# A change to a kernel

A Trainium2 kernel in raw Bass. Each change is traced through the code before it is run; then its result is given, and at the end why.

## The inputs

From the reference program:

~~~python
D_MODEL = 1024
BATCH = 1
SEQ = 256
DEPTH = 2
N_A_LAYERS = DEPTH // 2
N_B_LAYERS = DEPTH - N_A_LAYERS
HEAD_DIM = 64
A_HEADS = D_MODEL // (2 * HEAD_DIM)
A_VDIM = 2 * HEAD_DIM
A_QK_WIDTH = A_HEADS * 2 * HEAD_DIM
A_V_WIDTH = A_HEADS * A_VDIM
B_HEADS = D_MODEL // HEAD_DIM
B_WIDTH = B_HEADS * HEAD_DIM
FFN_HIDDEN = 256 * ((8 * D_MODEL // 3 + 255) // 256)
BLOCK_Q = 128
NUM_BUCKETS = 32
MAX_DISTANCE = 128
N_MOD = 9
EPS = 1e-6
DEPTH_2 = 1
N_MEM = 256
SC_WIDTH = D_MODEL
SC_KERNEL = 3
CF_WIDTH = D_MODEL
CF_KERNEL = 31
XA_HEADS = 4
XA_HEAD_DIM = D_MODEL // XA_HEADS
PEER_HEADS = 8
PEER_NKEYS = 128
PEER_TOPK = 16
PEER_QDIM = 256
PEER_HALF = PEER_QDIM // 2
PEER_EXPERTS = PEER_NKEYS * PEER_NKEYS
PEER_CHUNK = 128
IN_COLS = 3 * SC_WIDTH + 2 * CF_WIDTH + 2 * D_MODEL
_drawn_inputs = setup_inputs
def setup_inputs(seed=0):
    out = dict(first_inputs(seed))
    for name, value in second_inputs(seed + 1).items():
        if name != "x":
            out[name + "_2"] = value
    return out
def setup_inputs(seed=0):
    import zlib
    import numpy as np
    out = dict(_drawn_inputs(seed))
    spreads = {}
    factors = {'norm_g': 3.036,
     'a_lambda': 4.542,
     'a_subln_g': 3.97,
     'kv_ada_b': 3.365,
     'kv_norm_g': 4.913,
     'cf_b_pw1_2': 4.069,
     'cf_conv_b_2': 2.688,
     'cf_ln_g_2': 3.91,
     'cf_ln_b_2': 4.441,
     'cf_b_pw2_2': 3.095,
     'norm_xa_g_2': 8.0,
     'norm_mem_g_2': 7.204,
     'final_norm_g_2': 8.036,
     'norm_peer_g_2': 8.0,
     'peer_u_2': 2.673}
    for name, (base, spread) in spreads.items():
        noise = np.random.default_rng([zlib.crc32(name.encode()), seed]).standard_normal(out[name].shape)
        drawn = base * np.exp(spread * noise) if base else spread * noise
        out[name] = __import__('jax').numpy.asarray(drawn.astype(out[name].dtype))
    for name, factor in factors.items():
        out[name] = (out[name] * factor).astype(out[name].dtype)
    return out
~~~

## The kernel

This version passes the check below. Parts that the changes do not touch are left out, as marked.

~~~python
import math
from contextlib import ExitStack
import numpy as np
import concourse.bass as bass
from concourse import mybir
F32 = mybir.dt.float32
F32R = mybir.dt.float32r
U32 = mybir.dt.uint32
ACT = mybir.ActivationFunctionType
ALU = mybir.AluOpType
AX = mybir.AxisListType
P = 128
D = 1024
DC = D // P
SEQ = 256
TT = SEQ // P
# ... lines 17 to 27 left out
PH, NK, TK = 8, 128, 16
SLOTS_PER_TILE = PH * TK
# ... lines 30 to 38 left out
PAIR = 4 * P
# ... lines 40 to 47 left out
RING = 3
OUT_BANKS = (0, 1, 2, 3, 5, 6)
BANKS = len(OUT_BANKS)
BODY = 6
TILE = DC * 2 * P
# ... lines 53 to 75 left out
LIN = {}
FREE = []
CHUNK_UNIT = []
TILE_UNIT = []
TILE_WIDTH = []
LOW = []
def _plan():
    counts, unit, lows = {"a": 0, "d": 0}, 0, {"v": 0, "p": 0}
# ... lines 84 to 88 left out
    for name, tiles, width, who in _LIN:
        ln = Linear()
        ln.name, ln.tiles, ln.width = name, tiles, width
        ln.tile0, ln.chunk0, ln.unit0 = len(TILE_UNIT), len(FREE), unit
# ... lines 93 to 110 left out
        ln.unit_end, ln.freed_a, ln.freed_d = unit, counts["a"], counts["d"]
        LIN[name] = ln
_plan()
N_TILES = len(TILE_UNIT)
_SETS = ["n0", "n1", "attA", "n2", "n3", "n4", "n5", "attB", "n6", "n8", "cf", "n9", "attX", "n11"]
SET = {name: 8 * k for k, name in enumerate(_SETS)}
ESET = {name: 8 * k for k, name in enumerate(["c3", "merged", "n10"])}
RANK = {n: k for k, n in enumerate([0, 1, 2, 3, 5, 6, N_FINAL, N_MIX, N_MEM, N_XA, N_PEER])}
STEPS = [("A", c) for c in range(DC)] + [("B", c) for c in range(DC)] + [("X", c) for c in range(2)]
# ... lines 120 to 141 stand in the diff
LOW_STEP = {e: sum(LOW[g][0] == e for g in range(BODY)) for e in "vp"}
def summed(q):
    return q + 1 if q < DIRECT else q
def eaten(n):
# ... lines 146 to 148 left out
class Chain:
    def __init__(self, eng, sem):
        self.eng, self.sem, self.n, self.i, self.step = eng, sem, 0, None, 0
    def __call__(self, ins, lag=0):
        ins.then_inc(self.sem, 1)
# ... lines 154 to 157 left out
        self.i, self.step, self.start = i, step, self.n
# ... lines 159 to 164 left out
def build_program(nc, a, out):
    ctx = ExitStack()
    with ctx:
        def sb(name, shape, dt=F32):
            return ctx.enter_context(nc.sbuf_tensor(name, shape, dt))
        def sem(name):
            return ctx.enter_context(nc.semaphore(name))
        arena_at = (nc.sbuf_base + 31) // 32 * 32
        KF = 1024
        RAW_AT, WH_AT, WL_AT = 0, 6 * KF, 12 * KF
        MOD_AT, HH_AT, HL_AT, SQ_AT, KS_AT, VS_AT, X_AT = (18 * KF, 22 * KF, 24 * KF, 26 * KF, 28 * KF, 30 * KF, 32 * KF)
        WORK_AT = 34 * KF
        ARENA = 48 * KF
        sb("arena", [P, ARENA])
        def place(name, at_, n, dt=F32, parts=P):
            assert at_ + n <= ARENA
            return nc.alloc_sbuf_tensor_at(name, [parts, n], dt, offset=arena_at + 4 * at_)
        def three(t, k):
            return t[:, :].rearrange("p (a b) -> p a b", a=k)
# ... lines 184 to 202 stand in the diff
        bias = KS
        EH = three(place("EH", KS_AT, DC * SEQ, F32R), DC)
        VS = three(place("VS", VS_AT, TT * D), TT)
        EL = three(place("EL", VS_AT, DC * SEQ, F32R), DC)
        HTOK = three(place("HTOK", VS_AT, TT * D), TT)
        X = three(place("X", X_AT, DC * SEQ), DC)
        work = place("work", WORK_AT, 14 * KF)
        first = place("first", WORK_AT + 6 * KF, 4 * TILE)
        first_more = place("first_more", HH_AT, 2 * TILE)
        GUH = three(place("GUH", WORK_AT, FC * SEQ, F32R), FC)
        GUL = three(place("GUL", WORK_AT + FC * SEQ, FC * SEQ, F32R), FC)
        mod_acc = sb("mod_acc", [P, 3, PAIR])
# ... lines 215 to 221 left out
        ident = sb("ident", [P, P])
        ones = sb("ones", [P, P])
        mask = sb("mask", [P, SEQ])
        iota16 = sb("iota16", [P, TK])
# ... lines 226 to 244 left out
        def wk(lo, n, *shape):
            v = work[:, lo:lo + n]
            if len(shape) == 2:
                return v.rearrange("p (a b) -> p a b", a=shape[0])
            if len(shape) == 3:
                return v.rearrange("p (a b c) -> p a b c", a=shape[0], b=shape[1])
            return v
        silu = wk(2 * FC * SEQ, 512, 2, SEQ)
        graw = wk(2 * FC * SEQ + 512, 512, 2, SEQ)
        HEADS = A_HEADS // 2
        stg = three(place("stg", VS_AT, HEADS * 512), HEADS)
        T = wk(12288, 2048, DC, SEQ)
# ... lines 257 to 260 left out
        LG = wk(8192, 1024, 2, 2, SEQ)
# ... lines 262 to 268 left out
        U = wk(0, DC * UP, DC, UP)
        CV = wk(2064, DC * VP, DC, VP)
        C3 = wk(4352, 2048, DC, SEQ)
        MEM = C3
        Z = wk(6400, 2048, DC, SEQ)
        SG = wk(8448, 2048, DC, SEQ)
        CG = wk(10496, 2048, DC, SEQ)
        T0 = wk(12544, 512, 2, SEQ)
        T1 = wk(13056, 512, 2, SEQ)
# ... lines 278 to 286 stand in the diff
            v = mod_ring[:, at_mr[0]:at_mr[0] + n]
            at_mr[0] += n
            if dt is not None:
                v = v.bitcast(dt)
            return v if a0 is None else v.rearrange("p (a b) -> p a b", a=a0)
        gfin = mr(D)
        TV = mr(256, 2 * PH)
        TI = mr(256, 2 * PH, U32)
        TIF = mr(256, 2 * PH)
        FV = mr(128, PH)
        FP = mr(128, PH, U32)
        AI = mr(128, None, U32)
        BI = mr(128, None, U32)
        AF = mr(128)
# ... lines 301 to 310 stand in the diff
        ps = ctx.enter_context(nc.psum_tensor("ps", [P, 8, 512], F32))
        ps_norm = ps[:, 4, 0:SEQ]
        ps_mod = ps[:, 7, 0:8]
        ps_direct = ps[:, 6, 0:4]
        ps_s = (ps[:, 5:7, :], ps[:, 2:5:2, :])
        PT_BANK = (7, 3)
        ps_f = ps[0:B_HEADS, 4, 0:SEQ]
        SUBKEY_BANK = (4, 7)
        SUB_BANK = (1, 3, 0, 2)
        bias_line = nc.dram_tensor("bias_line", (A_HEADS, 512), F32).ap()
# ... lines 321 to 329 stand in the diff
        def first_tile(n):
            if n < 4:
                return first[:, n * TILE:(n + 1) * TILE]
            return first_more[:, (n - 4) * TILE:(n - 3) * TILE]
        def f32(ap):
            return ap.bitcast(F32)
        def low_wait(eng, g, i=None):
            e, n = LOW[g]
            eng.wait_ge(low[e], at(i, LOW_STEP[e], n))
# ... lines 339 to 342 left out
        w_loaded = [sem(f"w_loaded{s}") for s in range(RING)]
        hi_ready = sem("hi_ready")
        low = {"v": sem("low_by_vector"), "p": sem("low_by_pool")}
# ... lines 346 to 351 left out
        gfin_loaded = sem("gfin_loaded")
# ... lines 353 to 375 left out
        hl_ready = sem("hl_ready")
# ... lines 377 to 380 left out
        units_done = sem("units_done")
        freed = {"a": sem("freed_by_scalar"), "d": sem("freed_by_vector")}
# ... lines 383 to 407 left out
        tok_turned = sem("tok_turned")
        tok_ready = sem("tok_ready")
        sub_scores = sem("sub_scores")
        s_ready = sem("s_ready")
# ... lines 412 to 418 stand in the diff
        row_loaded = [sem(f"row_loaded{s}") for s in range(ROW_SLOTS)]
        rows_used = {"d": sem("rows_used_by_vector"), "t": sem("rows_used_by_tensor")}
        x_summed = sem("x_summed")
        zeros_ready = sem("zeros_ready")
        sums_done = sem("sums_done")
        y_ready = sem("y_ready")
# ... lines 425 to 428 left out
        def _(sp):
# ... lines 430 to 436 left out
            def tiles(name, t0=0, n=None, i=None):
                ln = LIN[name]
                for t in range(t0, t0 + (ln.tiles if n is None else n)):
                    g = ln.tile0 + t
                    if g >= RING:
                        low_wait(sp, g - RING, i)
                    src = a[name][t] if i is None else a[name][bass.ds(i * BODY + t, 1)].rearrange("a p f -> (a p) f")
                    sp.dma_start(slot(raw, g), src).then_inc(w_loaded[g % RING], 16)
# ... lines 445 to 482 left out
        def _(pool):
# ... lines 484 to 492 left out
            def split(g, i=None):
                if g < N_TILES and LOW[g][0] == "p":
                    pool.wait_ge(hi_ready, at(i, BODY, g + 1))
                    nc.gpsimd.tensor_tensor(slot(w_lo, g), slot(raw, g), f32(slot(w_hi, g)), ALU.subtract
                                            ).then_inc(low["p"], 1)
            def splits(name):
                ln = LIN[name]
                for g in range(ln.tile0, ln.tile0 + ln.tiles):
                    split(g)
# ... lines 502 to 511 left out
            def presum(n, k):
                if 0 < k < PRE:
                    pool.wait_ge(squares_ready, 8 * RANK[n] + k + 1)
                    ins = nc.gpsimd.tensor_tensor(SQ[:, 0, :], SQ[:, 0, :], SQ[:, k, :], ALU.add)
                    if k < PRE - 1:
                        step(ins)
                    else:
                        ins.then_inc(presum_ready, 1)
# ... lines 520 to 522 left out
            def hidden(n, w_in, w_out, nxt):
                def one(j, i=None):
# ... lines 525 to 530 left out
                    nc.gpsimd.tensor_tensor(lo, graw[:, j % 2, :], f32(hi), ALU.subtract).then_inc(hidden_lo, 1)
# ... lines 532 to 540 left out
            pool.sem_inc(hidden_lo, 2)
# ... lines 542 to 546 left out
            pool.wait_ge(units_done, LIN["f10_out"].unit_end)
# ... lines 548 to 555 left out
            lows("n8", T)
            second_lows("c3", C3)
            lows("cf", Z)
            second_lows("merged", SG)
            lows("n9", T)
            presums(N_XA)
            second_lows("n10", T)
# ... lines 563 to 594 stand in the diff
            def freed_wait(q, i):
                if i is None:
                    e, n = FREE[q - BANKS]
                    pe.wait_ge(freed[e], n)
                    return
                e, n = FREE[q - BANKS + 2 * BODY]
                pe.wait_ge(freed[e], i * BODY + (n - BODY))
            def product(out_, whole, split, k0, k1, first, last, left=False):
                for k in range(k0, k1):
                    for n, (u, v_) in enumerate(((0, 0), (0, 1), (1, 0))):
                        ops = (whole(u, k), split(v_, k))
                        ins = mm(out_, ops[1] if left else ops[0], ops[0] if left else ops[1],
# ... lines 607 to 613 left out
            def feat_tile(name, t, i=None, mid=None, new=None):
# ... lines 615 to 619 left out
                src = (EH, EL) if second else (HH, HL)
                if new is not None and t == 0:
                    hi_sem, lo_sem, n0 = (eh_ready, el_ready, ESET[new]) if second else (hh_ready, hl_ready, SET[new])
                    for part in range(2):
                        for m in range(2):
# ... lines 625 to 633 left out
                            if part == 1:
                                last.then_inc(units_done, 1)
# ... lines 636 to 677 left out
            def ffn(f, w_in, w_out, new, nxt, ada):
# ... lines 679 to 690 left out
                for t in range(16):
                    g = lo.tile0 + t
                    tile_wait(g)
                    m, half = t // 2, t % 2
# ... lines 695 to 713 left out
            def attention(kind):
# ... lines 715 to 752 left out
                def values(s):
# ... lines 754 to 764 left out
                    else:
                        for m in range(1 if kind == "A" else 2):
                            f = c * P + m * hw
                            rows = slice(m * hw, m * hw + hw)
# ... lines 769 to 830 left out
            pe.wait_ge(freed["a"], LIN["b_q"].freed_a)
# ... lines 832 to 865 left out
            pe.wait_ge(freed["a"], LIN["x_q"].freed_a)
            pe.wait_ge(freed["d"], LIN["x_v"].freed_d)
            attention("X")
            pe.wait_ge(attn_ready, STEP_END["X"])
            residual("x_o", "attX", N_PEER)
# ... lines 871 to 877 stand in the diff
                    for p_ in range(2):
# ... lines 879 to 906 stand in the diff
                for c in range(2):
                    last = mm(ps[:, 2 * t + c, 0:P], mask[:, 0:P], mask[:, 0:P], start=False, stop=True)
                last.then_inc(sums_done, 1)
        @block.scalar
        def _(act):
            step = Chain(act, act_step)
            f = nc.scalar.activation
            def split(g, i=None):
                if g >= N_TILES:
                    return
                act.wait_ge(w_loaded[g % RING], at(i, 16 * BODY // RING, 16 * (g // RING + 1)))
                if g >= RING:
                    act.wait_ge(units_done, at(i, 2 * BODY, TILE_UNIT[g - RING]))
                f(slot(w_hi, g), slot(raw, g), ACT.Copy).then_inc(hi_ready, 1)
            def preload(func):
                f(act_scratch[:, :], eps[:, :], func)
            def load_mod(n, i=None):
                if n >= 10:
                    act.wait_ge(mod_eaten, at(i, 4, eaten(n - 2)))
                src = a["ada"][n] if i is None else a["ada"][bass.ds(i * 4 + n, 1)].rearrange("a p f -> (a p) f")
                act.dma_start(mod_ring[:, (n % 2) * TILE:(n % 2 + 1) * TILE], src).then_inc(mod_loaded[n % 2], 16)
            def square(n, k, ready=None):
                if ready is not None:
                    act.wait_ge(freed["d"], ready)
                f(SQ[:, k, :], X[:, k, :], ACT.Square).then_inc(squares_ready, 1)
# ... lines 932 to 942 left out
            def norm_root(n):
                act.wait_ge(sumsq_ready, RANK[n] + 1)
                f(root[:, :], ps_norm, ACT.Sqrt, scale=1.0 / D, bias=eps[:, :]).then_inc(root_ready, 1)
            def shift_high(name, n):
                m0 = NORMS[n][1]
                for k in range(DC):
                    act.wait_ge(t_ready, 8 * n + k + 1)
                    f(HH[:, k, :], T[:, k, :], ACT.Identity, bias=mods[:, m0 + k:m0 + k + 1]).then_inc(hh_ready, 1)
            def norm_high(n, second=False):
                for k in range(DC):
                    act.wait_ge(t_ready, 8 * n + k + 1)
                    if second:
                        f(EH[:, k, :], T[:, k, :], ACT.Copy).then_inc(eh_ready, 1)
                    else:
                        f(HH[:, k, :], T[:, k, :], ACT.Copy).then_inc(hh_ready, 1)
            def take(name, q, dst, func=ACT.Copy, **kw):
                q = LIN[name].chunk0 + q
                act.wait_ge(units_done, CHUNK_UNIT[q])
                assert FREE[q][0] == "a"
                f(dst, ps[:, OUT_BANKS[q % BANKS], 0:SEQ], func, **kw).then_inc(freed["a"], 1)
            def bias_part(k):
                half = slice(k // 2 * HEADS, (k // 2 + 1) * HEADS)
# ... lines 965 to 976 left out
            def ffn(n, w_in, w_out, nxt, ada):
                ln = LIN[w_in]
                more = ada is not None
                def slot_(t, i=None):
# ... lines 981 to 988 left out
                    dst = GUH[:, t, :] if i is None else GUH[:, bass.ds(i * BODY + t, 1), :].rearrange("p a n -> p (a n)")
# ... lines 990 to 1173 left out
            for k in range(DC):
                act.wait_ge(centred, k // 4 + 1)
                f(SQ[:, k, :], Z[:, k, :], ACT.Square).then_inc(ln_sq, 1)
            split(LIN["sc_out"].tile0 + 3)
            act.wait_ge(ln_sum, 1)
            f(root[:, :], ps_norm, ACT.Sqrt, scale=1.0 / D, bias=eps[:, :]).then_inc(ln_root, 1)
            act.wait_ge(units_done, LIN["mix_b"].unit_end)
            for k in range(DC):
                act.wait_ge(ln_scaled, k // 4 + 1)
                f(Z[:, k, :], Z[:, k, :], ACT.Silu, scale=col("ln_g", k), bias=col("ln_b", k)).then_inc(ln_ready, 1)
                if k:
                    act.wait_ge(ln_ready, k)
                    f(HH[:, k - 1, :], Z[:, k - 1, :], ACT.Copy).then_inc(hh_ready, 1)
            act.wait_ge(ln_ready, DC)
            f(HH[:, DC - 1, :], Z[:, DC - 1, :], ACT.Copy).then_inc(hh_ready, 1)
            split(LIN["sc_out"].tile0 + 4)
            split(LIN["sc_out"].tile0 + 5)
            def merged_high(k):
                act.wait_ge(freed["d"], FREE[LIN["cf_out"].chunk0 + k][1])
                f(EH[:, k, :], SG[:, k, :], ACT.Copy).then_inc(eh_ready, 1)
            for t in range(4):
                split(LIN["cf_out"].tile0 + t + 2)
                if t == 1:
                    act.wait_ge(mem_loaded, 16)
                    for k in range(DC):
                        f(SQ[:, k, :], MEM[:, k, :], ACT.Square).then_inc(squares_ready, 1)
# ... lines 1200 to 1215 left out
            for t in range(4):
                split(LIN["x_q"].tile0 + t + 2)
                for q in (2 * t, 2 * t + 1):
                    take("x_q", q, QT[:, q, :], scale=(D // 4) ** -0.5)
            attention("X")
            residual("x_o", N_PEER)
            norm_root(N_PEER)
            norm_high(N_PEER)
            def sub_copies(h):
                for t in range(TT):
# ... lines 1226 to 1274 stand in the diff
            v = nc.vector
            def split(g, i=None):
                if g < N_TILES and LOW[g][0] == "v":
                    dve.wait_ge(hi_ready, at(i, BODY, g + 1))
                    v.tensor_tensor(slot(w_lo, g), slot(raw, g), f32(slot(w_hi, g)), ALU.subtract
                                    ).then_inc(low["v"], 1)
            def mod_acc_tile(n, i=None):
# ... lines 1282 to 1292 left out
                for j in range(4):
# ... lines 1294 to 1297 left out
                    if k < 2:
                        ins = v.tensor_scalar(acc, w[:, j, :], c_act[:, k:k + 1], None, ALU.mult)
                    else:
                        ins = v.scalar_tensor_tensor(acc, w[:, j, :], c_act[:, k:k + 1], acc, ALU.mult, ALU.add)
                    if j < 3:
                        step(ins, lag=1)
                    else:
                        ins.then_inc(mod_eaten, 1)
# ... lines 1306 to 1310 left out
            def mod_take(q, i=None):
                dve.wait_ge(modsum_ready, at(i, 2, summed(q)))
                if i is None:
                    dst, b = mods[:, 4 * q:4 * q + 4], col("ada_b", 4 * q, 4)
                else:
                    dst = mods[:, bass.ds(i * 8 + 4 * q, 4)]
                    b = prm[:, bass.ds(i * 8 + (COL["ada_b"] + 4 * q), 4)]
                v.tensor_tensor(dst, ps_mod[:, 0:4], b, ALU.add).then_inc(mods_ready, 1)
            def norm(n, src, name=None, mods_done=None, dst=None):
                g, m0 = NORMS[n]
                dst = T if dst is None else dst
# ... lines 1322 to 1328 left out
                def low(k):
# ... lines 1330 to 1339 left out
            def take(name, q, op):
                q = LIN[name].chunk0 + q
                dve.wait_ge(units_done, CHUNK_UNIT[q])
                assert FREE[q][0] == "d"
                op(ps[:, OUT_BANKS[q % BANKS], 0:SEQ]).then_inc(freed["d"], 1)
            def ffn(n, w_in, w_out, gate0, ada):
                ln = LIN[w_in]
                more = ada is not None
                def slot_(t, i=None):
# ... lines 1349 to 1540 left out
            def taps(c, k0, k1):
                for k in range(k0, k1):
# ... lines 1543 to 1548 left out
                    else:
                        ins = v.scalar_tensor_tensor(dst, x, w31, dst, ALU.mult, ALU.add)
# ... lines 1551 to 1619 left out
            def post(ins):
                ins.then_inc(dve_step, 1)
                step.n += 1
                return step.n
            def upto(mark):
                dve.wait_ge(dve_step, mark)
            def head_best(t, h):
                hps = (2 * h, 2 * h + 1)
                s_, ca, ca2 = S[t], CA[:, h % 2, :], CA2[:, h % 2, :]
                dve.wait_ge(s_ready, 2 * h + t + 1)
                upto(step.n - 2)
                top = [post(v.max(TV[:, hp, 0:8], s_[:, hp, :])) for hp in hps]
                yield
                cut = []
                for hp, m in zip(hps, top):
                    upto(m)
                    post(v.max_index(TI[:, hp, 0:8], TV[:, hp, 0:8], s_[:, hp, :]))
                    cut.append(post(v.match_replace(S2[:, hp, :], TV[:, hp, 0:8], s_[:, hp, :], -3.0e38)))
                    yield
                top = []
                for hp, m in zip(hps, cut):
                    upto(m)
                    top.append(post(v.max(TV[:, hp, 8:16], S2[:, hp, :])))
                yield
                for hp, m in zip(hps, top):
                    upto(m)
                    post(v.max_index(TI[:, hp, 8:16], TV[:, hp, 8:16], S2[:, hp, :]))
                yield
                pair = [P, TK, TK]
                m = post(v.tensor_tensor(ca.rearrange("p (a b) -> p a b", a=TK),
                                         TV[:, 2 * h, :].unsqueeze(2).broadcast_to(pair),
                                         TV[:, 2 * h + 1, :].unsqueeze(1).broadcast_to(pair), ALU.add))
                yield
                upto(m)
                m = post(v.max(FV[:, h, 0:8], ca))
                yield
                upto(m)
                post(v.max_index(FP[:, h, 0:8], FV[:, h, 0:8], ca))
                m = post(v.match_replace(ca2, FV[:, h, 0:8], ca, -3.0e38))
                yield
                upto(m)
                m = post(v.max(FV[:, h, 8:16], ca2))
                yield
# ... lines 1663 to 1683 stand in the diff
                    upto(m)
                    marks.append(post(v.tensor_copy(dst[:, cs], src[:, cs])))
                yield
# ... lines 1687 to 1764 stand in the diff
                for c in range(2):
                    cs = slice(c * 512, (c + 1) * 512)
# ... lines 1767 to 1803 stand in the diff
    n = np.maximum(rel, 0)
    exact = NB // 2
    large = exact + (np.log(np.maximum(n, 1).astype(np.float32) / exact) / math.log(MAX_DISTANCE / exact)
                     * (NB - exact)).astype(np.int32)
# ... lines 1808 to 1810 left out
def kernel(**inputs):
# ... lines 1812 to 1816 left out
    cat = _np.concatenate
# ... lines 1818 to 1849 left out
    a["prm"] = cat([
# ... lines 1851 to 1855 left out
        x["fgate_w"].reshape(DC, P, B_HEADS).transpose(1, 0, 2).reshape(P, -1)], axis=1)
    a["xT"] = x["x"][0].reshape(SEQ, DC, P).transpose(2, 1, 0)
    a["memT"] = x["mem_2"][0].reshape(SEQ, DC, P).transpose(2, 1, 0)
    a["rel_bias"] = x["rel_bias"]
    a["onehot"] = relative_buckets()
    a["a_lambda"] = x["a_lambda"].reshape(1, -1)
# ... lines 1862 to 1868 stand in the diff
        arrays["in_" + name] = _np.ascontiguousarray(v)
        aps[name] = nc.dram_tensor("in_" + name, v.shape, _mybir.dt.from_np(v.dtype), kind="ExternalInput").ap()
    out = nc.dram_tensor("out", (TT, P, D), _mybir.dt.float32, kind="ExternalOutput").ap()
    build_program(nc, aps, out)
    r = _run(nc, [arrays], core_ids=[0])
    return r.results[0]["out"].reshape(1, SEQ, D)
~~~

## The check

Each version is built for the chip and then run in the instruction-level simulator with its race detector on. The run must end, and the outputs must be finite and agree with the reference within bounds. A version can fail by a data race, a semaphore race, a deadlock, NaN or inf, wrong values, a read of memory that it has not written, or a refusal by the build. The simulator fills memory that was never written with NaN and refuses most reads of bytes that still belong to an earlier tile.

## Change 1, to the kernel above

~~~diff
--- before.py
+++ after.py
@@ -120,22 +120,18 @@
 STEP0 = {"A": 0, "B": 8, "X": 16}
 STEP_END = {"A": 8, "B": 16, "X": 18}
 EARLY_TAPS = 16
-GROUP = 16
-HALF = PH // 2
-N_GROUPS = SLOTS_PER_TILE // GROUP
-ROW_SLOTS = 32
-MATRIX_ROWS = sorted([*range(0, 27, 2), 9, 19])
-DIAGS = len(MATRIX_ROWS)
+BATCH = 4
+ROW_SLOTS = 16
 ROUNDS = SLOTS_PER_TILE // ROW_SLOTS
-def _consumers():
-    out, counts = [], {"d": 0, "t": 0}
-    for n in range(2 * TT * SLOTS_PER_TILE):
-        values = (n // SLOTS_PER_TILE) % 2 == 1
-        e = "t" if values and n % ROW_SLOTS in MATRIX_ROWS else "d"
-        counts[e] += 1
-        out.append((e, counts[e]))
-    return out
-ROW_USE = _consumers()
+DIAGS = (BATCH - 1) * ROW_SLOTS // BATCH
+N_ROWS = TT * SLOTS_PER_TILE
+N_HEADS = TT * PH
+AHEAD = 3
+def row_use(n):
+    b, k = divmod(n, BATCH)
+    return ("d", b + 1) if k == BATCH - 1 else ("t", (BATCH - 1) * b + k + 1)
+COEFS = [(n, n + BATCH) for n in range(0, N_ROWS - BATCH, BATCH)]
+COEFS += [(N_ROWS - 4, N_ROWS - 2), (N_ROWS - 2, N_ROWS - 1), (N_ROWS - 1, N_ROWS)]
 PRESUM = {n: k + 1 for k, n in enumerate([1, 2, 3, 5, 6, N_FINAL, N_XA, N_PEER])}
 PRE = 6
 LOWS_IN_ALL = {e: max(n for e_, n in LOW if e_ == e) for e in "vp"}
@@ -184,19 +180,17 @@
         raw = place("raw", RAW_AT, RING * TILE)
         w_hi = place("w_hi", WH_AT, RING * TILE, F32R)
         w_lo = place("w_lo", WL_AT, RING * TILE, F32R)
-        rows_ks = place("rows_ks", KS_AT, 2 * D)
-        rows_low = place("rows_low", RAW_AT, 18 * D)
-        rows_hh = place("rows_hh", HH_AT + D, D)
-        rows_high = place("rows_high", WORK_AT + 7 * KF, 7 * D)
-        rows_x = place("rows_x", X_AT, 2 * D)
-        rows_s = place("rows_s", WORK_AT, 2 * D)
-        ROWS = ([(rows_ks, k) for k in range(2)] + [(rows_low, k) for k in range(18)] + [(rows_hh, 0)]
-                + [(rows_high, k) for k in range(7)] + [(rows_x, k) for k in range(2)] + [(rows_s, k) for k in range(2)])
+        row_areas = [KS_AT, WORK_AT + 6 * KF, WORK_AT + 12 * KF, X_AT]
+        last3 = [g % RING for g in range(N_TILES - 3, N_TILES)]
+        row_areas += [RAW_AT + r * TILE for r in last3]
+        row_areas += [at_ + r * TILE for r in last3 for at_ in (WH_AT, WL_AT)]
+        row_areas += [HH_AT, WORK_AT + 8 * KF, WORK_AT + 10 * KF]
+        assert len(row_areas) == ROW_SLOTS
+        row_pair = [place(f"row_pair{k}", at_, 2 * D) for k, at_ in enumerate(row_areas)]
         diag = three(place("diag", HL_AT, DIAGS * P), DIAGS)
         mod_ring = place("mod_ring", MOD_AT, 2 * TILE)
         HH = three(place("HH", HH_AT, DC * SEQ, F32R), DC)
         HL = three(place("HL", HL_AT, DC * SEQ, F32R), DC)
-        YODD = place("YODD", HH_AT, D)
         SQ = three(place("SQ", SQ_AT, DC * SEQ), DC)
         XTOK = three(place("XTOK", SQ_AT, TT * D), TT)
         KS = three(place("KS", KS_AT, DC * SEQ), DC)
@@ -278,9 +272,8 @@
         ZB = wk(13568, 256)
         S = (wk(0, 2048, 2 * PH, NK), wk(2048, 2048, 2 * PH, NK))
         S2 = wk(4096, 2048, 2 * PH, NK)
-        CA = wk(6144, 512, 2, TK * TK)
-        CA2 = wk(6656, 512, 2, TK * TK)
-        NS = HALF * TK
+        CA = mod_acc[:, 1, :].rearrange("p (a n) -> p a n", a=2)
+        CA2 = mod_acc[:, 2, :].rearrange("p (a n) -> p a n", a=2)
         QP = wk(8192, 4096, 2 * PH, SEQ)
         at_mr = [0]
         def mr(n, a0=None, dt=None):
@@ -301,10 +294,10 @@
         BF = mr(128)
         I0 = mr(128)
         I1 = mr(128)
-        IDX = mr(256, 2, U32)
-        GT = mr(256, 2)
-        DOT = mr(256, 2)
-        CF = mr(256, 2)
+        IDX = mr(256, None, U32)
+        GT = mr(256)
+        DOT = mr(256)
+        CF = mr(256)
         GS = mr(16)
         YS = mr(4)
         assert at_mr[0] <= 2 * TILE
@@ -321,9 +314,10 @@
         bias_rows = nc.dram_tensor("bias_rows", (A_HEADS, P * 512), F32).ap()
         def col(name, k=0, n=1):
             return prm[:, COL[name] + k:COL[name] + k + n]
-        def row_slot(n):
-            ring_, k = ROWS[n % ROW_SLOTS]
-            return ring_[:, k * D:(k + 1) * D]
+        def row_u(n):
+            return row_pair[n % ROW_SLOTS][:, 0:D]
+        def row_v(n):
+            return row_pair[n % ROW_SLOTS][:, D:2 * D]
         def slot(ring_, g, width=None):
             lo = (g % RING) * TILE
             return ring_[:, lo:lo + (TILE_WIDTH[g] if width is None else width)]
@@ -412,7 +406,7 @@
         gate_diff = sem("gate_diff")
         gate_exp = sem("gate_exp")
         idx_ready = sem("idx_ready")
-        dots_ready = sem("dots_ready")
+        dots_done = sem("dots_done")
         gelu_ready = sem("gelu_ready")
         cf_ready = sem("cf_ready")
         diag_ready = sem("diag_ready")
@@ -563,32 +557,32 @@
             lows("attX", OT)
             presums(N_PEER)
             lows("n11", T)
-            splits("pq")
-            for n in range(2 * TT * SLOTS_PER_TILE):
-                seg, slot_ = n // SLOTS_PER_TILE, n % SLOTS_PER_TILE
-                t, rows = seg // 2, (a["peer_u"], a["peer_v"])[seg % 2]
-                if seg % 2 == 0 and slot_ % (HALF * TK) == 0:
-                    pool.wait_ge(idx_ready, 2 * t + slot_ // (HALF * TK) + 1)
+            pq = LIN["pq"]
+            def gather(n):
+                if n % TK == 0:
+                    pool.wait_ge(idx_ready, n // TK + 1)
                 if n == 2:
-                    for e in "vp":
-                        pool.wait_ge(low[e], LOWS_IN_ALL[e])
-                if n == 8:
-                    pool.wait_ge(units_done, LIN["pq"].unit_end)
-                if n == 22:
+                    pool.wait_ge(tok_turned, 4)
+                if n == 3:
+                    pool.wait_ge(tok_turned, 8)
+                if 7 <= n < 13:
+                    pool.wait_ge(units_done, CHUNK_UNIT[pq.chunk0 + 2 * (5 + (n - 7) // 2) + 1])
+                if n == 14:
                     pool.wait_ge(sub_scores, TT * PH)
-                if n == 26:
-                    pool.wait_ge(tok_turned, 4)
-                if n == 28:
-                    pool.wait_ge(tok_turned, 8)
-                if n == 30:
-                    pool.wait_ge(idx_ready, 2)
-                if n >= ROW_SLOTS and n % 2 == 0:
-                    for e, used in dict(ROW_USE[k] for k in (n - ROW_SLOTS, n - ROW_SLOTS + 1)).items():
-                        pool.wait_ge(rows_used[e], used)
+                if n >= ROW_SLOTS:
+                    e, used = row_use(n - ROW_SLOTS)
+                    pool.wait_ge(rows_used[e], used)
                 pool.indirect_dma_start(
-                    out=row_slot(n), out_offset=None, in_=rows,
-                    in_offset=bass.IndirectOffsetOnAxis(ap=IDX[:, t, slot_:slot_ + 1], axis=0),
+                    out=row_pair[n % ROW_SLOTS][:, :], out_offset=None, in_=a["peer_uv"],
+                    in_offset=bass.IndirectOffsetOnAxis(ap=IDX[:, n:n + 1], axis=0),
                 ).then_inc(row_loaded[n % ROW_SLOTS], 16)
+            for t in range(7):
+                split(pq.tile0 + t)
+            gather(0)
+            gather(1)
+            split(pq.tile0 + 7)
+            for n in range(2, N_ROWS):
+                gather(n)
         @block.tensor
         def _(pe):
             mm, turn = nc.tensor.matmul, nc.tensor.transpose
@@ -871,7 +865,9 @@
             def head_scores(h):
                 pe.wait_ge(freed["a"], FREE[LIN["pq"].chunk0 + 2 * h + 1][1])
                 for t in range(TT):
-                    if h >= 1:
+                    if h < 4:
+                        pe.wait_ge(tok_ready, 2 * h + t + 1)
+                    else:
                         pe.wait_ge(s_ready, 2 * (h - 1) + t + 1)
                     if h == 0 and t == 0:
                         pe.wait_ge(sub_loaded, 16)
@@ -879,28 +875,33 @@
                         last = mm(ps[:, SUBKEY_BANK[t], p_ * NK:(p_ + 1) * NK], QP[:, 2 * h + p_, t * P:(t + 1) * P],
                                   subk[:, p_, :], start=True, stop=True)
                     last.then_inc(sub_scores, 1)
+            def tok_turns(j):
+                for half in range(2):
+                    src, t = (T, X)[j // 2], j % 2
+                    if j:
+                        pe.wait_ge(s_ready, 2 * (j - 1) + half + 1)
+                    for c in range(4):
+                        last = turn(ps[:, SUBKEY_BANK[half], c * P:(c + 1) * P], src[:, 4 * half + c, t * P:(t + 1) * P],
+                                    ident[:, :])
+                    last.then_inc(tok_turned, 1)
             for t in range(8):
                 feat_tile("pq", t, new="n11", mid=(lambda: head_scores(t - 1)) if t else None)
+                if t < 4:
+                    tok_turns(t)
             head_scores(7)
-            for b in range(8):
-                src, t, half = (T, X)[b // 4], (b // 2) % 2, b % 2
-                if b >= 2:
-                    pe.wait_ge(tok_ready, b - 1)
-                for c in range(4):
-                    last = turn(ps[:, b % 2, c * P:(c + 1) * P], src[:, 4 * half + c, t * P:(t + 1) * P], ident[:, :])
-                last.then_inc(tok_turned, 1)
             pe.wait_ge(tok_ready, 8)
-            pe.wait_ge(s_ready, 2 * PH)
+            pe.wait_ge(freed["a"], LIN["pq"].freed_a)
             for t in range(TT):
                 for c in range(2):
                     last = mm(ps[:, 2 * t + c, :], ident[:, :], XTOK[:, t, c * 512:(c + 1) * 512], start=True, stop=False)
                 last.then_inc(x_summed, 1)
+            for t in range(TT):
                 with pe.Fori(0, ROUNDS) as i:
-                    for d, k in enumerate(MATRIX_ROWS):
+                    for d in range(DIAGS):
+                        k = d // (BATCH - 1) * BATCH + d % (BATCH - 1)
                         pe.wait_ge(diag_ready, i * DIAGS + (t * ROUNDS * DIAGS + d + 1))
-                        pe.wait_ge(row_loaded[k], i * 16 + 16 * ((2 * t + 1) * ROUNDS + 1))
                         for c in range(2):
-                            last = mm(ps[:, 2 * t + c, :], diag[:, d, :], row_slot(k)[:, c * 512:(c + 1) * 512],
+                            last = mm(ps[:, 2 * t + c, :], diag[:, d, :], row_v(k)[:, c * 512:(c + 1) * 512],
                                       start=False, stop=False)
                         last.then_inc(rows_used["t"], 1)
                 pe.wait_ge(zeros_ready, 1)
@@ -1226,49 +1227,50 @@
                     act.wait_ge(sub_scores, 2 * h + t + 1)
                     f(S[t][:, 2 * h:2 * h + 2, :].rearrange("p a n -> p (a n)"), ps[:, SUBKEY_BANK[t], 0:2 * NK],
                       ACT.Copy).then_inc(s_ready, 1)
+            def tok_copies(j):
+                dst, t = (HTOK, XTOK)[j // 2], j % 2
+                for half in range(2):
+                    act.wait_ge(tok_turned, 2 * j + half + 1)
+                    f(dst[:, t, half * 512:(half + 1) * 512], ps[:, SUBKEY_BANK[half], :], ACT.Copy).then_inc(tok_ready, 1)
             for t in range(8):
                 split(LIN["pq"].tile0 + t + 2)
-                for q in (2 * t, 2 * t + 1):
-                    take("pq", q, QP[:, q, :])
+                take("pq", 2 * t, QP[:, 2 * t, :])
                 if t:
                     sub_copies(t - 1)
+                take("pq", 2 * t + 1, QP[:, 2 * t + 1, :])
+                if t < 4:
+                    tok_copies(t)
             sub_copies(7)
-            for b in range(8):
-                dst = (HTOK, XTOK)[b // 4]
-                act.wait_ge(tok_turned, b + 1)
-                f(dst[:, (b // 2) % 2, (b % 2) * 512:(b % 2 + 1) * 512], ps[:, b % 2, :], ACT.Copy).then_inc(tok_ready, 1)
-            def gates_exp(n):
-                t, cs = n // 2, slice(n % 2 * HALF * TK, (n % 2 + 1) * HALF * TK)
-                act.wait_ge(gate_diff, n + 1)
-                f(GT[:, t, cs], GT[:, t, cs], ACT.Exp).then_inc(gate_exp, 1)
-            def diagonals(t, first, last):
-                for k in range(first, last):
-                    if k % ROW_SLOTS not in MATRIX_ROWS:
+            def gates_exp(g):
+                gt = GT[:, g * TK:(g + 1) * TK]
+                act.wait_ge(gate_diff, g + 1)
+                f(gt, gt, ACT.Exp).then_inc(gate_exp, 1)
+            def diagonals(first, last):
+                for n in range(first, last):
+                    e, used = row_use(n)
+                    if e != "t":
                         continue
-                    used = ROW_USE[(2 * t + 1) * SLOTS_PER_TILE + k][1]
                     if used > DIAGS:
                         act.wait_ge(rows_used["t"], used - DIAGS)
-                    f(diag[:, (used - 1) % DIAGS, :], ident[:, :], ACT.Copy, scale=CF[:, t, k:k + 1]).then_inc(diag_ready, 1)
-            def gelu(t, half):
-                cs = slice(half * NS, (half + 1) * NS)
-                act.wait_ge(dots_ready, 2 * t + half + 1)
-                f(DOT[:, t, cs], DOT[:, t, cs], ACT.Gelu).then_inc(gelu_ready, 1)
-                act.wait_ge(cf_ready, 2 * t + half + 1)
-            gates_exp(0)
-            gates_exp(1)
-            for t in range(TT):
-                gelu(t, 0)
-                diagonals(t, 0, ROW_SLOTS)
-                gelu(t, 1)
-                diagonals(t, ROW_SLOTS, SLOTS_PER_TILE)
-                if t == 0:
-                    gates_exp(2)
+                    f(diag[:, (used - 1) % DIAGS, :], ident[:, :], ACT.Copy, scale=CF[:, n:n + 1]).then_inc(diag_ready, 1)
+            def length(t):
                 preload(ACT.Sqrt)
                 act.wait_ge(y_ready, t + 1)
-                step(f(YODD[:, :], XTOK[:, t, :], ACT.Square, accum_out=YS[:, t:t + 1]))
+                step(f(HTOK[:, t, :], XTOK[:, t, :], ACT.Square, accum_out=YS[:, t:t + 1]))
                 f(YS[:, t:t + 1], YS[:, t:t + 1], ACT.Sqrt, scale=1.0 / D, bias=eps[:, :]).then_inc(yroot_ready, 1)
-                if t == 0:
-                    gates_exp(3)
+            for g in range(AHEAD):
+                gates_exp(g)
+            for j, (first, last) in enumerate(COEFS):
+                act.wait_ge(dots_done, last)
+                f(DOT[:, first:last], DOT[:, first:last], ACT.Gelu).then_inc(gelu_ready, 1)
+                act.wait_ge(cf_ready, j + 1)
+                diagonals(first, last)
+                if last == SLOTS_PER_TILE + ROW_SLOTS:
+                    length(0)
+                g = last // TK - 1 + AHEAD
+                if last % TK == 0 and g < N_HEADS:
+                    gates_exp(g)
+            length(1)
         @block.vector
         def _(dve):
             step = Chain(dve, dve_step)
@@ -1663,21 +1665,19 @@
                 upto(m)
                 post(v.max_index(FP[:, h, 8:16], FV[:, h, 8:16], ca2))
                 yield
-            def choose(t, half):
-                hs = slice(half * HALF, (half + 1) * HALF)
-                hp2 = slice(2 * half * HALF, 2 * (half + 1) * HALF)
-                n_ = HALF * TK
-                cs = slice(half * n_, (half + 1) * n_)
-                fp = FP[:, hs, :].rearrange("p h k -> p (h k)")
-                tif = TIF[:, hp2, :].rearrange("p (h s) k -> p h s k", s=2)
-                eqs = [room[:, hp2, :].rearrange("p a n -> p (a n)").rearrange("p (c j) -> p c j", c=n_) for room in (S[t], S2)]
-                e4s = [eq.rearrange("p (h k) j -> p h k j", h=HALF) for eq in eqs]
+            def choose(t, h):
+                hp2 = slice(2 * h, 2 * h + 2)
+                g = t * PH + h
+                cs, cg = slice(h * TK, (h + 1) * TK), slice(g * TK, (g + 1) * TK)
+                fp = FP[:, h, :]
+                tif = TIF[:, hp2, :]
+                eqs = [room[:, hp2, :].rearrange("p a n -> p (a n)").rearrange("p (c j) -> p c j", c=TK) for room in (S[t], S2)]
                 upto(step.n)
                 hi = post(v.tensor_scalar(AI[:, cs], fp, 4, None, ALU.logical_shift_right))
                 lo = post(v.tensor_scalar(BI[:, cs], fp, TK - 1, None, ALU.bitwise_and))
                 side_at = post(v.tensor_copy(TIF[:, hp2, :], TI[:, hp2, :]))
-                v.tensor_tensor(GT[:, t, cs].rearrange("p (h k) -> p h k", h=HALF), FV[:, hs, :],
-                                FV[:, hs, 0:1].broadcast_to([P, HALF, TK]), ALU.subtract).then_inc(gate_diff, 1)
+                v.tensor_tensor(GT[:, cg], FV[:, h, :], FV[:, h, 0:1].broadcast_to([P, TK]), ALU.subtract
+                                ).then_inc(gate_diff, 1)
                 yield
                 marks = []
                 for m, src, dst in ((hi, AI, AF), (lo, BI, BF)):
@@ -1687,78 +1687,56 @@
                 same = []
                 for m, src, eq in zip(marks, (AF, BF), eqs):
                     upto(m)
-                    same.append(post(v.tensor_tensor(eq, src[:, cs].unsqueeze(2).broadcast_to([P, n_, TK]),
-                                                     iota16[:, :].unsqueeze(1).broadcast_to([P, n_, TK]), ALU.is_equal)))
+                    same.append(post(v.tensor_tensor(eq, src[:, cs].unsqueeze(2).broadcast_to([P, TK, TK]),
+                                                     iota16[:, :].unsqueeze(1).broadcast_to([P, TK, TK]), ALU.is_equal)))
                     yield
                 upto(side_at)
                 for side in range(2):
                     upto(same[side])
-                    same[side] = post(v.tensor_tensor(e4s[side], e4s[side], tif[:, :, side, :].unsqueeze(2).broadcast_to(
-                        [P, HALF, TK, TK]), ALU.mult))
+                    same[side] = post(v.tensor_tensor(eqs[side], eqs[side], tif[:, side, :].unsqueeze(1).broadcast_to(
+                        [P, TK, TK]), ALU.mult))
                     yield
                 for m, dst, eq in zip(same, (I0, I1), eqs):
                     upto(m)
                     m = post(v.reduce_sum(dst[:, cs], eq, axis=AX.X))
                     yield
                 upto(m)
-                v.scalar_tensor_tensor(IDX[:, t, cs], I0[:, cs], float(NK), I1[:, cs], ALU.mult, ALU.add
+                v.scalar_tensor_tensor(IDX[:, cg], I0[:, cs], float(NK), I1[:, cs], ALU.mult, ALU.add
                                        ).then_inc(idx_ready, 1)
                 yield
-            def search(t):
-                for h in range(PH):
-                    yield from head_best(t, h)
-                    if h % HALF == HALF - 1:
-                        yield from choose(t, h // HALF)
-            def gates(t, half):
-                hs = slice(half * HALF, (half + 1) * HALF)
-                gt = GT[:, t, half * NS:(half + 1) * NS].rearrange("p (h k) -> p h k", h=HALF)
-                gs = GS[:, hs]
-                dve.wait_ge(gate_exp, 2 * t + half + 1)
+            def search(g):
+                yield from head_best(g // PH, g % PH)
+                yield from choose(g // PH, g % PH)
+            def gates(g):
+                gt, gs = GT[:, g * TK:(g + 1) * TK], GS[:, g:g + 1]
+                dve.wait_ge(gate_exp, g + 1)
                 step(v.reduce_sum(gs, gt, axis=AX.X))
                 step(v.reciprocal(gs, gs))
-                step(v.tensor_tensor(gt, gt, gs.unsqueeze(2).broadcast_to([P, HALF, TK]), ALU.mult))
-            for h in range(HALF):
-                for _ in head_best(0, h):
-                    pass
-            for _ in choose(0, 0):
-                pass
-            for h in range(HALF, PH, 2):
-                for _ in zip(head_best(0, h), head_best(0, h + 1)):
-                    pass
-            for _ in choose(0, 1):
-                pass
-            dve.wait_ge(tok_ready, 8)
-            dve.wait_ge(gfin_loaded, 16)
-            def dot(t, k):
-                n = 2 * t * SLOTS_PER_TILE + k
+                step(v.tensor_scalar(gt, gt, gs, None, ALU.mult))
+            def dot(n):
                 dve.wait_ge(row_loaded[n % ROW_SLOTS], 16 * (n // ROW_SLOTS + 1))
-                if k:
-                    dve.wait_ge(rows_used["d"], ROW_USE[n - 1][1])
-                v.scalar_tensor_tensor(row_slot(n), row_slot(n), 1.0, HTOK[:, t, :], ALU.mult, ALU.mult,
-                                       accum_out=DOT[:, t, k:k + 1]).then_inc(rows_used["d"], 1)
-            def weighted(t, k):
-                n = (2 * t + 1) * SLOTS_PER_TILE + k
-                used = ROW_USE[n][1] - 1
-                i = used - ROW_USE[(2 * t + 1) * SLOTS_PER_TILE - 1][1]
-                y = YODD[:, :] if i % 2 else XTOK[:, t, :]
-                dve.wait_ge(row_loaded[n % ROW_SLOTS], 16 * (n // ROW_SLOTS + 1))
-                if i < 2:
-                    ins = v.tensor_scalar(y, row_slot(n), CF[:, t, k:k + 1], None, ALU.mult)
-                elif k == SLOTS_PER_TILE - 3:
-                    dve.wait_ge(rows_used["d"], used)
-                    dve.wait_ge(sums_done, t + 1)
-                    step(v.tensor_tensor(XTOK[:, t, :], XTOK[:, t, :], YODD[:, :], ALU.add))
-                    ins = v.scalar_tensor_tensor(YODD[:, :], row_slot(n), CF[:, t, k:k + 1],
-                                                 ps[:, 2 * t:2 * t + 2, :].rearrange("p a b -> p (a b)"), ALU.mult, ALU.add)
+                v.scalar_tensor_tensor(row_u(n), row_u(n), 1.0, HTOK[:, n // SLOTS_PER_TILE, :], ALU.mult, ALU.mult,
+                                       accum_out=DOT[:, n:n + 1]).then_inc(dots_done, 1)
+            def coefficients(j):
+                first, last = COEFS[j]
+                dve.wait_ge(gelu_ready, j + 1)
+                v.tensor_tensor(CF[:, first:last], DOT[:, first:last], GT[:, first:last], ALU.mult).then_inc(cf_ready, 1)
+            def weighted(n, j):
+                t, used = n // SLOTS_PER_TILE, row_use(n)[1]
+                y = XTOK[:, t, :]
+                dve.wait_ge(cf_ready, j + 1)
+                if n % SLOTS_PER_TILE < BATCH:
+                    dve.wait_ge(x_summed, TT)
+                    ins = v.tensor_scalar(y, row_v(n), CF[:, n:n + 1], None, ALU.mult)
                 else:
                     dve.wait_ge(rows_used["d"], used - 1)
-                    ins = v.scalar_tensor_tensor(y, row_slot(n), CF[:, t, k:k + 1], y, ALU.mult, ALU.add)
+                    ins = v.scalar_tensor_tensor(y, row_v(n), CF[:, n:n + 1], y, ALU.mult, ALU.add)
                 ins.then_inc(rows_used["d"], 1)
-            def coefficients(t, half):
-                cs = slice(half * NS, (half + 1) * NS)
-                dve.wait_ge(gelu_ready, 2 * t + half + 1)
-                v.tensor_tensor(CF[:, t, cs], DOT[:, t, cs], GT[:, t, cs], ALU.mult).then_inc(cf_ready, 1)
-                dve.wait_ge(cf_ready, 2 * t + half + 1)
+            def total(t):
+                dve.wait_ge(sums_done, t + 1)
+                dve.wait_ge(rows_used["d"], (t + 1) * SLOTS_PER_TILE // BATCH)
+                v.tensor_tensor(XTOK[:, t, :], XTOK[:, t, :], ps[:, 2 * t:2 * t + 2, :].rearrange("p a b -> p (a b)"), ALU.add
+                                ).then_inc(y_ready, 1)
             def finish(t):
                 dve.wait_ge(yroot_ready, t + 1)
                 step(v.reciprocal(YS[:, 2 + t:3 + t], YS[:, t:t + 1]))
@@ -1767,37 +1745,42 @@
                     v.scalar_tensor_tensor(XTOK[:, t, cs], XTOK[:, t, cs], YS[:, 2 + t:3 + t], gfin[:, cs],
                                            ALU.mult, ALU.mult).then_inc(yo_ready, 1)
             v.memset(mask[:, :], 0.0).then_inc(zeros_ready, 1)
-            later = search(1)
-            for t in range(TT):
-                for k in range(SLOTS_PER_TILE):
-                    dot(t, k)
-                    if t:
-                        next(later, None)
-                    if t and k == GROUP:
-                        finish(0)
-                    if k == NS:
-                        dve.wait_ge(rows_used["d"], ROW_USE[2 * t * SLOTS_PER_TILE + NS - 1][1])
-                        dve.sem_inc(dots_ready, 1)
-                    if k == NS + GROUP:
-                        gates(t, 0)
-                        coefficients(t, 0)
-                    if k == NS + 2 * GROUP:
-                        gates(t, 1)
-                dve.wait_ge(rows_used["d"], ROW_USE[2 * t * SLOTS_PER_TILE + SLOTS_PER_TILE - 1][1])
-                dve.sem_inc(dots_ready, 1)
-                dve.wait_ge(x_summed, t + 1)
-                for k in range(SLOTS_PER_TILE):
-                    if k == GROUP:
-                        coefficients(t, 1)
-                    if k % ROW_SLOTS in MATRIX_ROWS:
-                        continue
-                    weighted(t, k)
-                    if t == 0:
-                        next(later, None)
-                        if k % 4 == 3:
-                            next(later, None)
-                dve.wait_ge(rows_used["d"], ROW_USE[(2 * t + 2) * SLOTS_PER_TILE - 1][1])
-                v.tensor_tensor(XTOK[:, t, :], XTOK[:, t, :], YODD[:, :], ALU.add).then_inc(y_ready, 1)
+            for g in range(AHEAD - 1):
+                for _ in search(g):
+                    pass
+            dve.wait_ge(tok_ready, 4)
+            for n in range(N_ROWS):
+                head, k = n // TK, n % TK
+                if k == 0:
+                    later = search(head + AHEAD) if head + AHEAD < N_HEADS else iter(())
+                dot(n)
+                if n == BATCH - 1:
+                    for _ in search(AHEAD - 1):
+                        pass
+                    gates(0)
+                    gates(1)
+                if k % BATCH == 0 and n:
+                    coefficients(n // BATCH - 1)
+                if k % BATCH == 1 and n > BATCH:
+                    weighted(n - 2, n // BATCH - 1)
+                for _ in range(2 if k % BATCH > 1 else 1):
+                    next(later, None)
+                if k == TK - 1:
+                    for _ in later:
+                        pass
+                if k == 9 and 1 < head + 1 < N_HEADS:
+                    gates(head + 1)
+                if n == SLOTS_PER_TILE + 10:
+                    total(0)
+                if n == SLOTS_PER_TILE + 24:
+                    dve.wait_ge(gfin_loaded, 16)
+                    finish(0)
+                if n == N_ROWS - 2:
+                    coefficients(len(COEFS) - 3)
+            coefficients(len(COEFS) - 2)
+            coefficients(len(COEFS) - 1)
+            weighted(N_ROWS - 1, len(COEFS) - 1)
+            total(1)
             finish(1)
 def relative_buckets():
     rel = 255 - np.arange(512)
@@ -1862,7 +1845,7 @@
     a["fgate_b"] = x["fgate_b"].reshape(-1, 1)
     a["subkT"] = x["peer_subkeys_2"][0].transpose(2, 0, 1)
     a["final_norm_g"] = x["final_norm_g_2"].reshape(1, -1)
-    a["peer_u"], a["peer_v"] = x["peer_u_2"][0], x["peer_v_2"][0]
+    a["peer_uv"] = cat([x["peer_u_2"][0], x["peer_v_2"][0]], axis=1)
     nc = _bacc.Bacc("TRN2", target_bir_lowering=False, num_devices=1)
     arrays, aps = {}, {}
     for name, v in a.items():
~~~

### Trace

1. Hunks in order.
- Constants: `BATCH = 4`, `ROW_SLOTS = 16`, `DIAGS = 12`, `N_ROWS = 256`, `N_HEADS = 16`, `AHEAD = 3`, with `row_use` and `COEFS` in place of `ROW_USE`.
- Buffers: sixteen `row_pair` areas of 2048 floats over KS, work, X, raw, w_hi, w_lo and HH. YODD is gone.
- `CA` and `CA2` move to `mod_acc[:, 1]` and `[:, 2]`. IDX, GT, DOT and CF become flat.
- `dots_ready` becomes `dots_done`.
- Pool: `gather(n)` fetches u and v in one row, and the splits of pq are placed around it.
- Tensor: `tok_turns` moves into the pq loop on banks 4 and 7, and the x sums for both tiles come first.
- Scalar: `tok_copies`, coefficients by `COEFS`, `length`.
- Vector: per-head search, `dot`, `coefficients`, `weighted`, `total`.
- Host: `peer_uv`.

2. Sizes. `mod_acc[:, 1, :]` has 512 floats, two halves of 256, which `rearrange("p (a b)", a=TK)` fills. DIAGS*P = 1536 fits the 2048 at HL_AT. A row of `peer_uv` has 2048 floats, equal to `row_pair`. In `choose`, the two planes of S hold 256 floats, viewed as 16 by 16. The mr total is unchanged. No SBUF tensor grows.

3. Do the row areas overlap live data? Slot 0 is KS, free as before. Slot 1 is work 6144..8192, left by CA; S2 ends at 6144 and QP starts at 8192. Slot 2 is T. `gather(2)` waits `tok_turned` 4, which are the turns of j=0 and 1, the ones that read T. Slot 3 is X, waited by `tok_turned` 8. Slots 7..12 are w_hi and w_lo of pq tiles 5, 6 and 7. For n=7 the index is 2*5+1 = 11, for n=9 it is 13, for n=11 it is 15, and these are the second chunks of exactly those tiles. Slot 13 is HH, after n=11 has waited for chunk 15. Slots 14 and 15 are QP, after `sub_scores` 16.

4. Slots 4, 5 and 6 are raw of tiles 5, 6 and 7. The removed lines waited `low[e]` for both engines. Is any read of raw left open? The Scalar read is covered where Pool waits `hi_ready` before its split. Vector splits, if any, stand before the search in Vector's order (those lines are left out), so `idx_ready` follows them. Pool's own split 7 is followed by `gather(2)` to `gather(6)` with no wait on `low["p"]`. The Pool queue is a strict FIFO, and this DMA's descriptors are made by Pool's own Q7 cores. The Trainium skill also says that consecutive Pool instructions are no barrier between those cores. Four gathers stand between split 7 and the write at n=6, while n=4 and n=5 follow splits 5 and 6 with more between. That is distance, not a semaphore. This is the one ordering that no printed wait closes.

5. Banks 4 and 7. Tensor issues tile 0, turns(0), tile 1 with scores(0), turns(1). scores(0) waits `tok_ready` 1 and 2. turns(1) waits `s_ready` 1 and 2. scores(1) waits `tok_ready` 3 and 4. turns(3) waits `s_ready` 5 and 6, scores(3) waits `tok_ready` 7 and 8, and scores(4) waits `s_ready` 7 and 8. Each write follows the copy of the same bank. Scalar runs take 0, take 1, tok_copies(0), take 2, sub_copies(0), take 3, tok_copies(1). Each of these needs only earlier Tensor work, whether `mid` lies before, between or after the chunks. No cycle.

6. First trips on Vector. search(0) and search(1) run, then `tok_ready` 4. At n=0, `later` is search(3), and it advances once, once and twice before n=3, where the whole of search(2) runs. Does the nesting break anything? Head 3 uses `CA[:, 1]` and head 2 uses `CA[:, 0]`; the TV, TI and S planes are separate. search(3) has made four advances, all before its `gate_diff` and `idx_ready`, so head 2 still increments both first. Gates 0 and 1 then wait for `gate_exp`, and Scalar reaches these after sub_copies(7). gates_exp(2) needs `gate_diff` 3, posted by search(2) before gates(0). This closes.

7. Coefficients. 63 entries cover 0..252, then (252,254), (254,255), (255,256): 66 in all. At n=4 `coefficients(0)` runs, and Scalar needs `dots_done` 4. At n=5 `weighted(3, 0)` runs. At n=253 it is `weighted(251, 62)`. At n=254 entry 63 runs, and entries 64 and 65 after the loop. Vector waits on each gelu only after the dots it needs are issued.

8. Gates before use: gates(2) at n=25 against first use at n=36, gates(3) at n=41 against 52. Scalar's gates_exp(3) follows last=16, and search(3) is drained at n=15.

9. Row reuse. `gather(16)` waits `rows_used["t"]` 1. The dot on row 0 precedes it through `dots_done`, gelu, cf and diag. `gather(19)` waits `rows_used["d"]` 1 from `weighted(3)`, issued at n=5. Row 255 maps to ("d", 64). Tensor lost its `row_loaded` wait, but `diag_ready` follows the dot that waited for the same row pair. k runs 0,1,2,4,5,6,...,14, matching `(used - 1) % DIAGS`, with 96 diagonals per tile.

10. Sums. `weighted(3)` overwrites XTOK[0] after `x_summed` 2, so Tensor has read both tiles. Banks 0..3 start after `freed["a"]` of pq. total(0) at n=138 waits `sums_done` 1 and 32 weighted rows; the 32nd was issued at n=129. Scalar runs length(0) after last=144, with HTOK[0] as scratch; all dots of tile 0 are past. finish(0) at n=152 is reachable, since coefficients(35) ran at n=144. total(1) has 64 rows. `total` has one PSUM input.

11. The mask memset now precedes the searches. Its attention readers precede pq, and Vector's earlier norm waits rest on them. `mod_acc[:, 1]` and `[:, 2]` were last read for the modulations, which Vector has already taken. Neither gives a race.

12. Forecast. Counts, coefficients and liveness agree on every trip traced. The riskiest new access is `gather(6)` over the raw tile that Pool's split 7 reads. It rests on Pool's own queue order and the line order `split(pq.tile0 + 7)` before `for n in range(2, N_ROWS)`, not on a semaphore. If the race detector does not count that order, the failure is a data race. A pass is somewhat more likely.

Verdict before the run: it passes the check (chance of passing: 60 in 100).

### Result

The version failed with a data race.

~~~text
RaceCondition: Single-core race (core 0)
WRITE(row_pair4_56) without proper synchronization with prior op READ(raw_49) which is Pool instruction #286, but this WRITE is only synchronized with Pool instructions through #285. The current op is SDMA packets on SWDGE queue 0 (qPoolDynamic) engines 0,1,2,3,4,5,6,7,8,9,10,11,12,13,14,15 (#4 on engine 0).
Prior Instruction I-1546 :  PL TensorTensor wait:S[hi_ready]>=246 out=[dt.float32r@w_lo_51_set+4096:[[6144, 128], [1, 2048]]] in=[dt.float32@raw_49_set+4096:[[6144, 128], [1, 2048]], dt.float32@w_hi_50_set+4096:[[6144, 128], [1, 2048]]] op=AluOpType.subtract  update:S[low_by_pool]++1
Current Instruction I-1568 :  PL DMACopy out=[dt.float32@row_pair4_56_set:[[2048, 128], [1, 2048]]] in=[dt.float32@in_peer_uv_set:[[2048, 16384], [1, 2048]], dt.uint32@mod_ring_69_set+2820:[[4096, 128], [1, 1]], R[Pool_last_index_1566]] queue=qPoolDynamic mode=Copy oob_is_err=True cce_op=AluOpType.bypass single_packet=False ant_dge_precooked=False  update:S[row_loaded4]+=16
~~~

## Trying a fix

Step 4 found this fault. `raw_49` at 4096 is ring slot 2; `hi_ready` 246 makes it tile 245, `N_TILES - 3`, pq tile 5, Pool #286. `row_pair4` lies there. The repair awaits `low` at n=4, covering `row_pair4` to `row_pair6`, whichever engine split their tiles.

~~~diff
--- before.py
+++ after.py
@@ -566,4 +566,7 @@
                 if n == 3:
                     pool.wait_ge(tok_turned, 8)
+                if n == 4:
+                    for e in "vp":
+                        pool.wait_ge(low[e], LOWS_IN_ALL[e])
                 if 7 <= n < 13:
                     pool.wait_ge(units_done, CHUNK_UNIT[pq.chunk0 + 2 * (5 + (n - 7) // 2) + 1])
~~~

The two waits ask for the final counts of `low`, so every split has read its raw tile before `gather(4)`, `gather(5)` and `gather(6)` write there. Pool has issued split 7 before `gather(2)`, and Vector's splits likely stand before its searches, so no new cycle is expected. The areas from `row_pair7` on are guarded through `units_done` and `sub_scores`. A second race among the new aliases, first reached after row 4, remains the main risk. Chance of passing: 82 in 100.

The patched version passed the check.

The run confirms that the two restored `low` waits close the reported race, and it shows no second one; the patched version was not run on a chip. They cure the fault. At n == 4 they ask for the final counts, so `gather(4)` and `gather(5)` give up possible overlap with the splits of later tiles. That Vector's splits stand before its searches was a guess at left-out lines, marked likely.

## Why change 1 failed

The deciding rule is the race detector's, as its message shows: issue order on Pool does not make an earlier instruction complete, for a DMA that Pool issues as well. The Trainium skill's GPSIMD page points the same way, in saying that each Q7 core goes on when its own share is done. The passing kernel held the `low` waits at n == 2, before its first `rows_low` write. Whether a chip is exposed too was not measured, and no version was run on a chip.

The trace in hindsight. Step 4 wrote "That is distance, not a semaphore". Step 12 then rested the pass on "Pool's own queue order and the line order" and gave 60. That assumed the checker might count issue order as completion. The rule that step 4 itself cited, read against the deleted loop over `low[e]`, was enough to forecast a failure.

Step 12 also named `gather(6)` as the riskiest access. The first uncovered write is `gather(4)`, because `row_areas[4]` is already the first raw area and n == 4 adds no wait.

Step 3 passed slot 1 as "left by CA" without asking which wait orders its earlier users. `CA` and `CA2` held only work 6144..7168; the rest was `rows_high`, first written in the passing kernel after the `units_done` wait at n == 8. The patched version adds no wait at n == 1 and passes, so no run shows a fault there. The recounts of `COEFS` (66), the diagonals (96 per tile) and the 64 Vector rows hold.

To carry over. When a change drops a completion wait before Pool-issued DMAs that reuse a buffer which Pool compute reads or writes, look for a semaphore wait, direct or through another engine, or an explicit drain, that proves the last such access finished. Pool's issue order and other instructions in between do not replace it.
